# A change to a kernel

A Trainium2 kernel in Tile. Each change is traced through the code before it is run; then its result is given, and at the end why.

## The inputs

From the reference program:

~~~python
D_MODEL = 1024
BATCH = 1
SEQ = 256
DEPTH = 1
CHUNK = 64
LEFT_CHUNKS = 8
BAND = LEFT_CHUNKS + 1
N_HEADS = 16
HEAD_DIM = 64
D_ATTN = N_HEADS * HEAD_DIM
MAX_REL = 128
D_RNN = D_MODEL
N_RG_BLOCKS = 16
RG_BLOCK = D_RNN // N_RG_BLOCKS
CONV_W = 4
RG_C = 8.0
D_FF = ((8 * D_MODEL // 3 + 255) // 256) * 256
IN_COLS = 3 * D_ATTN + 2 * D_RNN + 2 * D_MODEL
EPS = 1e-6
NEG_INF = -1e30
DEPTH_2 = 2
N_A = DEPTH_2 // 2
N_B = DEPTH_2 - N_A
D_FF_2 = ((8 * D_MODEL // 3 + 127) // 128) * 128
FFN_RES_SCALE = 0.5
D_A = 2 * D_MODEL
CHUNK_2 = 128
SGU_GROUPS = 8
SGU_GROUP_DIM = D_A // SGU_GROUPS
SB_HEADS = 16
SB_HEAD_DIM = D_MODEL // SB_HEADS
SB_KV_HEADS = 4
SB_GROUP = SB_HEADS // SB_KV_HEADS
Q_BLOCK = 128
NORM_EPS = 1e-6
LN_EPS = 1e-5
_drawn_inputs = setup_inputs
def setup_inputs(seed=0):
    out = dict(first_inputs(seed))
    for name, value in second_inputs(seed + 1).items():
        if name != "x":
            out[name + "_2"] = value
    return out
def setup_inputs(seed=0):
    import zlib
    import numpy as np
    out = dict(_drawn_inputs(seed))
    spreads = {}
    factors = {'b_merge': 25.842,
     'conv_b': 3.2,
     'b_rg_r': 45.292,
     'b_rg_i': 30.01,
     'ffn_norm_2': 3.855,
     'mix_norm_2': 3.931,
     'a_ln_g_2': 32.289,
     'a_ln_b_2': 32.185,
     'a_b_s_2': 4.838,
     'kv_norm_2': 19.639,
     'final_norm_2': 8.295}
    for name, (base, spread) in spreads.items():
        noise = np.random.default_rng([zlib.crc32(name.encode()), seed]).standard_normal(out[name].shape)
        drawn = base * np.exp(spread * noise) if base else spread * noise
        out[name] = __import__('jax').numpy.asarray(drawn.astype(out[name].dtype))
    for name, factor in factors.items():
        out[name] = (out[name] * factor).astype(out[name].dtype)
    return out
~~~

## The kernel

This version passes the check below. Parts that the changes do not touch are left out, as marked.

~~~python
import numpy as np
import concourse.bacc as bacc
import concourse.bass as bass
import concourse.tile as tile
from concourse import mybir
from concourse.bass_utils import run_bass_kernel_spmd
from concourse.masks import make_identity
F32 = mybir.dt.float32
F32R = mybir.dt.float32r
BF16 = mybir.dt.bfloat16
AF = mybir.ActivationFunctionType
ALU = mybir.AluOpType
AX = mybir.AxisListType.X
PSUM = bass.MemoryType.PSUM
S = 256
D = 1024
FF = 2816
NJ = FF // 128
NEG = -1e30
NB = 8
LA = NB - 1
NRAW = 3
def ffn_plan(n):
    w, o = f"{n}_in", f"{n}_out"
    g = [[("K", w, kp, (0, NJ, 1, NJ + 1)) for kp in pair] for pair in ((0, 1), (2, 3))]
    for kind, i in ffn_order():
        if kind == "G":
            g.append([("A", w, i), ("A", w, NJ + i)])
        else:
            g.append([("R", o, 2 * i), ("R", o, 2 * i + 1)])
    return g
def ffn_order():
    seq, j, r = [("G", 2), ("G", 3), ("G", 4), ("R", 0)], 5, 1
    while j < NJ:
        for _ in range(2):
            if j < NJ:
                seq.append(("G", j))
                j += 1
        seq.append(("R", r))
        r += 1
    return seq + [("R", i) for i in range(r, NJ // 2)]
def kplan(w, cts):
    return [[("K", w, kp, cts) for kp in pair] for pair in ((0, 1), (2, 3))]
def aplan(w, cts):
    return [[("A", w, cts[i]), ("A", w, cts[i + 1])] for i in range(0, len(cts), 2)]
def rplan(w, n):
    return [[("R", w, i), ("R", w, i + 1)] for i in range(0, n, 2)]
# ... lines 48 to 53 left out
    g += kplan("w_in", (16, 17, 18, 19)) + kplan("w_in", (20, 21, 22, 23))
    g += aplan("w_in", (0, 8)) + rplan("rnn_out", 8)
    for j in range(1, 8):
        g += aplan("w_in", (j, 8 + j))
    g += rplan("attn_out", 8)
    g += kplan("w_o", (0, 1, 2, 3)) + kplan("w_o", (4, 5, 6, 7))
    g += ffn_plan("f0")
    g += ffn_plan("f1")
    for c in range(4):
        g += kplan("a_in", tuple(16 + 4 * c + i for i in range(4)))
    g += aplan("a_in", range(16)) + rplan("a_out", 16)
    g += ffn_plan("f2")
    g += ffn_plan("f3")
    g += kplan("kv", (0, 1, 2, 3))
    g += aplan("q2", range(8))
    o = [("K", "o2", kp, tuple(range(4 * half, 4 * half + 4))) for half, kp in O2_ORDER]
    g += [[o[i], o[i + 1]] for i in range(0, 8, 2)]
    g += ffn_plan("f4")
    return g
PLAN = make_plan()
PARAMS = [
    ("norm_mix_g", 8), ("conv_w", 32), ("conv_b", 8), ("b_r", 8), ("b_i", 8), ("lam", 8),
    ("b_merge", 16), ("norm_ffn_g", 8), ("final_norm_g", 8), ("ffn_norm", 32), ("mix_norm", 16),
    ("ln_g", 16), ("ln_b", 16), ("kv_norm", 8), ("final_norm", 8),
]
OFF = {}
NPAR = 0
for _n, _c in PARAMS:
    OFF[_n] = NPAR
    NPAR += _c
class Builder:
    def __init__(self, tc, dram, pools):
        self.tc, self.nc, self.dram = tc, tc.nc, dram
        self.cp, self.rawp, self.hlp, self.accp, self.wkp = pools
        self.ci = 0
        self.preps = 0
        self.loads = 0
        self.raw = {}
        self.hl = {}
        self.gens = []
        self.R = None
        self.rcol = None
    @property
    def gi(self):
        return self.ci // 2
    def take(self):
        h, l = self.hl.pop(self.ci)
        spec = PLAN[self.ci // 2][self.ci % 2]
        self.ci += 1
        return h, l, spec
    def sb(self, name, shape, dt=F32):
        return self.cp.tile(shape, dt, tag=name, name=name)
    def wk(self):
        return self.wkp.tile([128, 2, 256], F32, tag="wk", name="wk")
    def acc(self):
        return self.accp.tile([128, 2, 256], F32, tag="acc", name="acc")
    def load(self):
        g = self.loads
        if g >= len(PLAN):
            return
        self.loads += 1
        self.raw[g] = self.rawp.tile([128, 2048], F32, tag="raw", name="raw")
        self.nc.sync.dma_start(self.raw[g], self.dram["w"][g])
        if g == 4:
            self.nc.sync.dma_start(self.gw, self.dram["gates"])
    def prep(self, pieces=1):
        n = self.preps
        g, c = divmod(n, 2)
        if g >= len(PLAN):
            return
        self.preps += 1
        nc = self.nc
        raw = self.raw[g][:, c * 1024:(c + 1) * 1024]
        h = self.hlp.tile([128, 1024], F32R, tag="h", name="h")
        l = self.hlp.tile([128, 1024], F32R, tag="l", name="l")
        w = 1024 // pieces
        for i in range(pieces):
            s = slice(i * w, (i + 1) * w)
            nc.scalar.activation(h[:, s], raw[:, s], AF.Copy)
            nc.vector.tensor_tensor(l[:, s], raw[:, s], h[:, s].bitcast(F32), op=ALU.subtract)
        self.hl[n] = (h, l)
        if c == 1:
            del self.raw[g]
            if self.loads < g + 1 + NRAW:
                self.load()
    def spawn(self, gen):
        self.gens.append(gen)
    def start(self, gen):
        next(gen)
        self.gens.append(gen)
    def refill(self, most=2):
        ahead = LA if self.ci > 12 else 4
        for _ in range(most):
            if self.preps < self.ci + ahead:
                self.prep()
    def rounds(self, n=2):
        for _ in range(n):
            keep = []
            for g in self.gens:
                try:
                    next(g)
                    keep.append(g)
                except StopIteration:
                    pass
            self.gens = keep
    def drain(self):
        while self.gens:
            self.rounds(1)
    def group(self, kinds, emit, mid=None, end=None, fills=(2, 2)):
        g = self.gi
        assert tuple(c[0:2] for c in PLAN[g]) == kinds, (g, PLAN[g], kinds)
        for c, hook in ((0, mid), (1, end)):
            emit(c, *self.take())
            if hook:
                hook()
            self.rounds()
            self.refill(fills[c])
    def mm(self, out, lhsT, rhs, start, stop):
        self.nc.tensor.matmul(out, lhsT, rhs, start=start, stop=stop, skip_group_check=True)
    def mm3(self, out, wh, wl, xh, xl, start, stop):
        self.mm(out, wh, xh, start, False)
        self.mm(out, wh, xl, False, False)
        self.mm(out, wl, xh, False, stop)
    def pe_k(self, h, l, kp, xs, outs):
        XH, XL = xs
        order = [(kk, o) for kk in range(2) for o in range(4)]
        if kp == 3:
            order = [(kk, o) for o in range(4) for kk in range(2)]
        for kk, o in order:
            k = 2 * kp + kk
            s = slice(kk * 512 + o * 128, kk * 512 + o * 128 + 128)
            self.mm3(outs[o], h[:, s], l[:, s], XH[:, k, :], XL[:, k, :],
                     start=(k == 0 and o % 2 == 0), stop=(k == 7))
    def pe_a(self, h, l, xs, out, first):
        XH, XL = xs
        for k in range(8):
            s = slice(k * 128, k * 128 + 128)
            self.mm3(out, h[:, s], l[:, s], XH[:, k, :], XL[:, k, :], start=(first and k == 0), stop=(k == 7))
    def pe_r(self, h, l, zh, zl, accs, first, last):
        for o in range(8):
            s = slice(o * 128, o * 128 + 128)
            self.mm3(accs[o // 2][:, o % 2, :], h[:, s], l[:, s], zh, zl,
                     start=(first and o % 2 == 0), stop=last)
    def pe_nat(self, h, l, kp, xs, banks):
        XH, XL = xs
        for kk in range(2):
            k = 2 * kp + kk
            s = slice(kk * 512, kk * 512 + 512)
            for t in range(2):
                ts = slice(t * 128, t * 128 + 128)
                out = banks[t].rearrange("p a b -> p (a b)")
                self.mm(out, XH[:, k, ts], h[:, s], k == 0, False)
                self.mm(out, XH[:, k, ts], l[:, s], False, False)
                self.mm(out, XL[:, k, ts], h[:, s], False, k == 7)
    def par(self, name, i, n=1):
        return self.P[:, OFF[name] + i:OFF[name] + i + n]
    def split_h(self, p, src, g, xs):
        for f in range(2):
            k = 2 * p + f
            self.nc.scalar.activation(xs[0][:, k, :], src[p][:, f, :], AF.Copy, scale=self.par(*g(k)))
    def split_l(self, p, src, g, xs):
        for f in range(2):
            k = 2 * p + f
            self.nc.vector.scalar_tensor_tensor(
                xs[1][:, k, :], src[p][:, f, :], self.par(*g(k)), xs[0][:, k, :].bitcast(F32),
                op0=ALU.mult, op1=ALU.subtract)
    def squares(self, src, dst):
        nc = self.nc
        for p in range(4):
            nc.scalar.activation(dst[p], src[p], AF.Square)
        for p in range(1, 4):
            nc.vector.tensor_tensor(dst[0], dst[0], dst[p], op=ALU.add)
        nc.vector.tensor_tensor(dst[0][:, 0, :], dst[0][:, 0, :], dst[0][:, 1, :], op=ALU.add)
    def stat_mm(self, acc, st, col, first):
        for t in range(2):
            self.mm(st[:, 0, col + t:col + t + 1], acc[:, 0, t * 128:(t + 1) * 128], self.ones[:, 0:1], first and t == 0, True)
    def rpow(self, dst, src):
        self.nc.gpsimd.tensor_tensor(dst, src, self.mhalf[:, 0:src.shape[1]], op=ALU.pow)
    def bcast_mm(self, bank, half, col, start):
        for t in range(2):
            self.mm(bank[:, half, t * 128:(t + 1) * 128], col[:, t:t + 1].to_broadcast([128, 128]), self.ident,
                    start and t == 0, True)
    def stats_a(self, pool=None, kv=False):
        nc = self.nc
        self.st = (pool or self.acc)()
        self.R, self.rcol = (self.Rkv, self.rckv) if kv else (self.Rt, self.rc)
        self.stat_mm(self.sq[0], self.st, 0, True)
        nc.vector.tensor_scalar(self.v2, self.st[:, 0, 0:2], 1.0 / D, 1e-6, op0=ALU.mult, op1=ALU.add)
        self.rpow(self.rcol, self.v2)
    def stats_b(self):
        self.bcast_mm(self.st, 1, self.rcol, False)
        self.nc.scalar.activation(self.R, self.st[:, 1, :], AF.Copy)
    def Rpair(self):
        return self.R.unsqueeze(1).to_broadcast([128, 2, 256])
    def mulR(self, dst, bank):
        self.nc.vector.tensor_tensor(dst, bank, self.Rpair(), op=ALU.mult)
    def hl_split(self, src, zh, zl):
        self.nc.scalar.activation(zh, src, AF.Copy)
        self.nc.vector.tensor_tensor(zl, src, zh.bitcast(F32), op=ALU.subtract)
    def resid(self, p, bank, scale):
        if scale == 1.0:
            self.nc.vector.tensor_tensor(self.X[p], bank, self.X[p], op=ALU.add)
        else:
            self.nc.vector.scalar_tensor_tensor(self.X[p], bank, scale, self.X[p], op0=ALU.mult, op1=ALU.add)
    def setup(self):
        nc, dram = self.nc, self.dram
        self.P = self.sb("par", [128, 224])[:, 0:NPAR]
        self.X = [self.sb(f"x{p}", [128, 2, 256]) for p in range(4)]
        self.XS = (self.sb("xh", [128, 8, 256], F32R), self.sb("xl", [128, 8, 256], F32R))
        self.RR = [self.sb(f"rr{i}", [128, 8, 256], F32R) for i in range(4)]
        self.SA = self.sb("sa", [128, 2080])[:, 0:8 * 259]
        self.SL = {c: self.sb("s" + c, [128, 2048]) for c in "bcdfgh"}
        self.ident = self.sb("ident", [128, 128])
        self.ones = self.sb("ones", [128, 128])
        self.mhalf = self.sb("mhalf", [128, 2])
        self.Rt = self.sb("rt", [128, 256])
        self.R1 = self.sb("r1t", [128, 256])
        self.Rkv = self.sb("rkv", [128, 256])
        self.rckv = self.sb("rckv", [128, 16])[:, 0:2]
        self.v2 = self.sb("v2", [128, 2])
        self.rc = self.sb("rc", [128, 2])
        self.tiny = self.sb("tiny", [128, 1])
        self.c8 = self.sb("c8", [128, 8])
        self.nc8 = self.sb("nc8", [128, 8])
        self.half = self.sb("half", [128, 24])
        self.sq = self.view("b", 4)
        nc.scalar.dma_start(self.P, dram["par"])
        x_load = lambda p: nc.sync.dma_start(self.X[p], dram["x"][:, 2 * p:2 * p + 2, :])
        for f in range(2):
            nc.sync.dma_start(self.X[0][:, f, :], dram["x"][:, f, :])
        self.warm_up()
        for g in range(2):
            t = self.rawp.tile([128, 2048], F32, tag="raw", name="raw")
            for c in range(2):
# ... lines 288 to 300 left out
    def warm_up(self):
        nc = self.nc
        nc.vector.memset(self.SL["c"][:, 0:64], 0.0)
        junk = self.SL["c"][:, 0:64].bitcast(BF16)
        bank = self.wk()
        for _ in range(40):
            self.mm(bank[:, 0, 0:128], junk, junk, True, True)
        nc.scalar.preload_act_table_set("exp_and_others")
    def view(self, c, n):
        t = self.SL[c]
        w = 2048 // n
        return [t[:, i * w:(i + 1) * w].rearrange("p (a b) -> p a b", b=256) for i in range(n)]
    def start_k(self, kinds, outs, fills=((2, 2), (2, 2))):
        for gi in range(2):
            self.group(kinds, lambda c, h, l, s: self.pe_k(h, l, s[2], self.XS, outs), fills=fills[gi])
    def block1(self):
        nc, dram = self.nc, self.dram
        SA, SL, RR = self.SA, self.SL, self.RR
# ... lines 319 to 333 left out
        w = ("A", "w_in")
        b = [self.wk(), self.wk()]
        self.start_k((("K", "w_in"),) * 2, [b[0][:, 0, :], b[0][:, 1, :], b[1][:, 0, :], b[1][:, 1, :]])
        def xr_ev(bank, p):
            self.mulR(xr[:, 2 * p:2 * p + 2, 3:259], bank)
            yield
        def a_group(dst_ev, first=None, hold=False):
            bank = self.wk()
            self.group((w, w), lambda c, h, l, s: self.pe_a(h, l, self.XS, bank[:, c, :], c == 0), mid=first,
                       end=None if hold else lambda: self.spawn(dst_ev(bank)))
            return bank
        b.append(a_group(None, self.stats_a, hold=True))
        def first():
            self.stats_b()
            for p in range(3):
                self.spawn(xr_ev(b[p], p))
        a_group(lambda bk: xr_ev(bk, 3), first)
        self.spawn(self.lru(xr, xc, rt, it, gr, gb, ga, gw))
        def mul_ev(dst, p):
            def f(bank):
                self.mulR(dst[:, 2 * p:2 * p + 2, :], bank)
                yield
            return f
# ... lines 357 to 362 left out
        V = SL["c"].rearrange("p (t c) -> p t c", c=1024)
        for cg in range(2):
            banks = [self.wk(), self.wk()]
            def v_ev(banks=banks, cg=cg):
                for t in range(2):
                    nc.scalar.activation(V[:, t, cg * 512:(cg + 1) * 512], banks[t].rearrange("p a b -> p (a b)"),
                                         AF.Copy, scale=self.rcol[:, t:t + 1])
                    yield
# ... lines 371 to 375 left out
        PT = self.carve("b", 1024, 2, 384) + self.carve("d", 1536, 1, 384) + self.carve("f", 1536, 1, 384)
# ... lines 377 to 379 left out
        OH, OL = RR[2], RR[3]
        def att(j, bank, s_alloc, t_alloc):
# ... lines 382 to 391 left out
            for h in range(2):
                ps = s_alloc().rearrange("p a b -> p (a b)")
                sps.append(ps)
                r = slice(64 * h, 64 * h + 64)
                self.mm(ps[:, 0:128], q[r, 0, 0:128], q[r, 1, 0:128], True, True)
                self.mm(ps[:, 128:384], q[r, 0, 128:256], q[r, 1, :], False, True)
            ss = [sS[(2 * j + h) % 4] for h in range(2)]
            sm = [small[:, (2 * j + h) % 4, :] for h in range(2)]
            def bias_add(h):
                nc.vector.scalar_tensor_tensor(ss[h], sps[h][:, 0:384], 0.125, bt[:, h, :], op0=ALU.mult, op1=ALU.add)
            def maxes(h):
                nc.vector.tensor_reduce(sm[h][:, 0:1], ss[h][:, 0:128], AX, ALU.max, negate=True)
                nc.vector.tensor_reduce(sm[h][:, 1:2], ss[h][:, 128:384], AX, ALU.max, negate=True)
            def exps(h):
                nc.scalar.activation(ss[h][:, 0:128], ss[h][:, 0:128], AF.Exp, bias=sm[h][:, 0:1],
                                     accum_out=sm[h][:, 2:3])
                nc.scalar.activation(ss[h][:, 128:384], ss[h][:, 128:384], AF.Exp, bias=sm[h][:, 1:2],
                                     accum_out=sm[h][:, 3:4])
            def norm(h):
                nc.vector.reciprocal(sm[h][:, 4:6], sm[h][:, 2:4])
                nc.vector.tensor_scalar(ss[h][:, 0:128], ss[h][:, 0:128], sm[h][:, 4:5], None, op0=ALU.mult)
                nc.scalar.activation(ss[h][:, 128:384], ss[h][:, 128:384], AF.Copy, scale=sm[h][:, 5:6])
# ... lines 414 to 437 left out
            yield
            ob = self.wk()
            for kt in range(2):
                for h in range(2):
                    r = slice(64 * h, 64 * h + 64)
                    hc = slice((2 * j + h) * 64, (2 * j + h) * 64 + 64)
                    self.mm(ob[r, 0, kt * 128:256], V[:, kt, hc], pts[h][:, kt * 256:kt * 128 + 256], kt == 0, kt == 1)
            self.hl_split(ob[:, 0, :], OH[:, j, :], OL[:, j, :])
            yield
        def qk_group(j):
            pool = self.wk if j in (0, 6, 7) else self.acc
            bank = self.wk()
            self.group((w, w), lambda c, h, l, s: self.pe_a(h, l, self.XS, bank[:, c, :], c == 0),
                       end=lambda: self.start(att(j, bank, pool, pool)),
                       fills=(0, 2))
# ... lines 453 to 458 left out
        def yb_ev():
            for p in range(4):
                sl = slice(2 * p, 2 * p + 2)
                nc.vector.scalar_tensor_tensor(gb[:, sl, :], gb[:, sl, :], 1.0, accs[p], op0=ALU.add, op1=ALU.mult)
                if p % 2:
                    yield
# ... lines 465 to 468 left out
        MH, ML = RR[0], RR[1]
        for r in range(3):
            self.group((("R", "attn_out"),) * 2,
                       lambda c, h, l, s: self.pe_r(h, l, OH[:, s[2], :], OL[:, s[2], :], accs2, s[2] == 0, False))
        def merge(p):
            sl = slice(2 * p, 2 * p + 2)
            nc.vector.scalar_tensor_tensor(ga[:, sl, :], ga[:, sl, :], 1.0, accs2[p], op0=ALU.add, op1=ALU.mult)
            nc.vector.tensor_tensor(ga[:, sl, :], ga[:, sl, :], gb[:, sl, :], op=ALU.add)
            nc.scalar.activation(MH[:, sl, :], ga[:, sl, :], AF.Copy)
        def merge_l(p):
            sl = slice(2 * p, 2 * p + 2)
            nc.vector.tensor_tensor(ML[:, sl, :], ga[:, sl, :], MH[:, sl, :].bitcast(F32), op=ALU.subtract)
# ... lines 481 to 483 left out
        for half in range(2):
            b = [self.wk(), self.wk()]
            outs = [b[0][:, 0, :], b[0][:, 1, :], b[1][:, 0, :], b[1][:, 1, :]]
            def fin(b=b, half=half):
                for i in range(2):
                    p = 2 * half + i
                    self.resid(p, b[i], 0.5)
                    self.split_h(p, self.X, gf, self.XS)
                for i in range(2):
                    self.split_l(2 * half + i, self.X, gf, self.XS)
# ... lines 494 to 498 left out
    def carve(self, c, off, n, w):
        return [self.SL[c][:, off + i * w:off + (i + 1) * w] for i in range(n)]
    def lru(self, xr, xc, rt, it, gr, gb, ga, gw):
        nc, P = self.nc, self.par
        SA, SL, RR = self.SA, self.SL, self.RR
        A2 = SA[:, 0:2048]
        def conv(k):
            nc.scalar.activation(xc[:, k, :], xr[:, k, 0:256], AF.Identity, bias=P("conv_b", k), scale=P("conv_w", k))
            for j in range(1, 4):
                nc.vector.scalar_tensor_tensor(xc[:, k, :], xr[:, k, j:j + 256], P("conv_w", 8 * j + k), xc[:, k, :],
                                               op0=ALU.mult, op1=ALU.add)
        def c_const():
            lam = P("lam", 0, 8)
            t = self.sb("lamt", [128, 4, 8])
            ng, u, q, s = (t[:, i, :] for i in range(4))
            nc.vector.tensor_scalar(ng, lam, -1.0, None, op0=ALU.mult)
            nc.vector.tensor_tensor(u, ng, lam, op=ALU.max)
            nc.scalar.activation(u, u, AF.Exp, scale=-1.0)
            nc.vector.tensor_scalar(q, u, 2.0, None, op0=ALU.add)
            nc.vector.reciprocal(q, q)
            nc.vector.tensor_tensor(s, u, q, op=ALU.mult)
            nc.vector.tensor_tensor(q, s, s, op=ALU.mult)
            nc.vector.tensor_scalar(u, q, 1.0 / 15, 1.0 / 13, op0=ALU.mult, op1=ALU.add)
            for d in (11, 9, 7, 5, 3, 1):
                nc.vector.tensor_tensor(u, u, q, op=ALU.mult)
                nc.vector.tensor_scalar(u, u, 1.0 / d, None, op0=ALU.add)
            nc.vector.tensor_tensor(u, u, s, op=ALU.mult)
            nc.vector.tensor_scalar(ng, ng, 0.0, None, op0=ALU.max)
            nc.vector.scalar_tensor_tensor(u, u, 2.0, ng, op0=ALU.mult, op1=ALU.add)
            nc.vector.tensor_scalar(self.c8, u, 8.0, None, op0=ALU.mult)
            nc.vector.tensor_scalar(self.nc8, u, -8.0, None, op0=ALU.mult)
        c_const()
        nc.vector.tensor_scalar(self.half[:, 0:8], P("b_i", 0, 8), 0.5, None, op0=ALU.mult)
        nc.vector.tensor_scalar(self.half[:, 8:24], P("b_merge", 0, 16), 0.5, None, op0=ALU.mult)
        yield
        for k in range(4):
            conv(k)
            yield
            yield
        for p in range(4):
            banks = [self.acc(), self.acc()]
            for wi in range(2):
                for f in range(2):
                    self.mm(banks[wi][:, f, :], gw[:, wi * 8 + 2 * p + f, :], xc[:, 2 * p + f, :], f == 0, True)
            if p < 2:
                conv(2 * p + 4)
            yield
            for f in range(2):
                k = 2 * p + f
                nc.scalar.activation(rt[:, k, :], banks[0][:, f, :], AF.Sigmoid, bias=P("b_r", k))
            yield
            if p < 2:
                conv(2 * p + 5)
            yield
            for f in range(2):
                k = 2 * p + f
                nc.scalar.activation(it[:, k, :], banks[1][:, f, :], AF.Tanh, bias=self.half[:, k:k + 1], scale=0.5)
            yield
            sl = slice(2 * p, 2 * p + 2)
            nc.vector.scalar_tensor_tensor(it[:, sl, :], it[:, sl, :], 1.0, xc[:, sl, :], op0=ALU.add, op1=ALU.mult)
        yield
        tt, aa = xc, rt
        for k in range(8):
            nc.scalar.activation(tt[:, k, :], rt[:, k, :], AF.Tanh, scale=self.c8[:, k:k + 1])
            if k % 2:
                yield
        for k in range(8):
            nc.scalar.activation(aa[:, k, :], rt[:, k, :], AF.Exp, scale=self.nc8[:, k:k + 1])
            if k % 2:
                yield
        for i in range(2):
            s = slice(i * 1024, (i + 1) * 1024)
            nc.scalar.activation(A2[:, s], SL["c"][:, s], AF.Square)
            yield
            nc.vector.scalar_tensor_tensor(SL["b"][:, s], A2[:, s], 1.0, SL["b"][:, s], op0=ALU.add, op1=ALU.mult)
            yield
        for i in range(2):
            s = slice(i * 1024, (i + 1) * 1024)
            nc.scalar.activation(SL["b"][:, s], SL["b"][:, s], AF.Sqrt, bias=self.tiny)
            yield
            nc.vector.scalar_tensor_tensor(SL["d"][:, s], SL["d"][:, s], 0.5, SL["b"][:, s], op0=ALU.mult, op1=ALU.mult)
            yield
        hh = A2.rearrange("p (a b) -> p a b", b=256)
        for k in range(8):
            nc.vector.tensor_tensor_scan(hh[:, k, :], aa[:, k, :], it[:, k, :], 0.0, op0=ALU.mult, op1=ALU.add)
            if k % 2:
                sl = slice(k - 1, k + 1)
# ... lines 586 to 599 left out
    def tail_group(self, name, ks, zf, accs, fin, fin_l):
# ... lines 601 to 604 left out
        for p in range(4):
            for o in (2 * p, 2 * p + 1):
                for i, k in enumerate(ks):
                    s = slice(o * 128, o * 128 + 128)
                    zh, zl = zf(k)
                    self.mm3(accs[p][:, o % 2, :], hl[i][0][:, s], hl[i][1][:, s], zh, zl, start=False, stop=(i == 1))
            fin(p)
            if p:
                fin_l(p - 1)
        fin_l(3)
        self.rounds(1)
        self.refill()
    def ffn(self, n, fin, fin_l, stats=None, nat=False, more=None):
        nc = self.nc
        a, r = ("A", f"{n}_in"), ("R", f"{n}_out")
        HH, HL = self.RR[0], self.RR[1]
        tmp = [self.SA[:, i * 512:(i + 1) * 512].rearrange("p (a b) -> p a b", b=256) for i in range(4)]
        def ev(j, bank):
            t = tmp[j % 4]
            self.mulR(t, bank)
            yield
            nc.scalar.activation(t[:, 0, :], t[:, 0, :], AF.Silu)
            yield
            if nat:
                nc.vector.scalar_tensor_tensor(t[:, 1, :], t[:, 0, :], 0.5, t[:, 1, :], op0=ALU.mult, op1=ALU.mult)
            else:
                nc.vector.tensor_tensor(t[:, 1, :], t[:, 0, :], t[:, 1, :], op=ALU.mult)
            yield
            self.hl_split(t[:, 1, :], HH[:, j % 8, :], HL[:, j % 8, :])
            yield
        b = [self.wk(), self.wk()]
        self.start_k((("K", f"{n}_in"),) * 2, [b[0][:, 0, :], b[0][:, 1, :], b[1][:, 0, :], b[1][:, 1, :]],
                     ((2, 2), (0, 0)) if more else ((2, 2), (2, 2)))
        sa, sbb = stats or (self.stats_a, self.stats_b)
        def first():
            sbb()
            for j in range(3):
                self.spawn(ev(j, b[j]))
        accs = None
        for kind, i in ffn_order():
            if kind == "G":
                bank = self.wk()
                if i == 2:
                    b.append(bank)
                self.group((a, a), lambda c, h, l, s: self.pe_a(h, l, self.XS, bank[:, c, :], c == 0),
                           mid={2: sa, 3: first}.get(i), fills=(0, 1) if more and i < 4 else (2, 2),
                           end=more if i == 2 else lambda: self.spawn(ev(i, bank)))
            elif i < NJ // 2 - 1:
                if accs is None:
                    accs = self.ffn_accs(nat)
                self.group((r, r), lambda c, h, l, s: (self.pe_rn if nat else self.pe_r)(
                    h, l, HH[:, s[2] % 8, :], HL[:, s[2] % 8, :], accs, not nat and s[2] == 0, False))
        zf = lambda k: (HH[:, k % 8, :], HL[:, k % 8, :])
        if nat:
            self.tail_nat(f"{n}_out", (NJ - 2, NJ - 1), zf, accs, fin)
        else:
            self.tail_group(f"{n}_out", (NJ - 2, NJ - 1), zf, accs, lambda p: fin(p, accs[p]), fin_l)
    def ffn_accs(self, nat):
        accs = [self.acc() for _ in range(4)]
        if nat:
            for b in range(4):
                t, cg = divmod(b, 2)
                for i in range(4):
                    k = 4 * cg + i
                    self.mm(accs[b][:, i // 2, (i % 2) * 128:(i % 2) * 128 + 128],
                            self.X[k // 2][:, k % 2, t * 128:(t + 1) * 128], self.ident, i == 0, False)
        return accs
    def pe_rn(self, h, l, zh, zl, accs, first, last, banks=range(4)):
        for b in banks:
            t, cg = divmod(b, 2)
            out = accs[b].rearrange("p a b -> p (a b)")
            s, ts = slice(cg * 512, cg * 512 + 512), slice(t * 128, t * 128 + 128)
            self.mm(out, zh[:, ts], h[:, s], first, False)
            self.mm(out, zh[:, ts], l[:, s], False, False)
            self.mm(out, zl[:, ts], h[:, s], False, last)
    def tail_nat(self, name, ks, zf, accs, fin):
        g = self.gi
        assert [c[:3] for c in PLAN[g]] == [("R", name, k) for k in ks]
        hl = [self.take()[:2] for c in range(2)]
        self.rounds(1)
        for b in range(4):
            for i, k in enumerate(ks):
                self.pe_rn(hl[i][0], hl[i][1], *zf(k), accs, False, i == 1, (b,))
            fin(b, accs[b])
    def boundary(self, scale, g, xs=None):
        xs = xs or self.XS
        def fin(p, bank):
            self.resid(p, bank, scale)
            self.split_h(p, self.X, g, xs)
        def fin_l(p):
            self.split_l(p, self.X, g, xs)
        return fin, fin_l
    def block2(self):
        nc, dram, P = self.nc, self.dram, self.par
        SA, SL, RR = self.SA, self.SL, self.RR
        XG = self.view("c", 4)
        def fin(p, bank):
            self.resid(p, bank, 1.0)
            for f in range(2):
                k = 2 * p + f
                nc.vector.tensor_scalar(XG[p][:, f, :], self.X[p][:, f, :], P("final_norm_g", k), None, op0=ALU.mult)
            self.split_h(p, XG, lambda k: ("ffn_norm", k), self.XS)
        def fin_l(p):
            self.split_l(p, XG, lambda k: ("ffn_norm", k), self.XS)
        self.ffn("f0", fin, fin_l)
        sq2 = self.view("d", 4)
        self.squares(self.X, self.sq)
        self.squares(XG, sq2)
        r1c = self.sb("r1c", [128, 2])
        s2 = self.sb("s2", [128, 4])
        def early():
            self.st = self.acc()
            self.R, self.rcol = self.Rt, self.rc
            self.stat_mm(self.sq[0], self.st, 0, True)
            nc.vector.tensor_scalar(self.v2, self.st[:, 0, 0:2], 1.0 / D, 1e-6, op0=ALU.mult, op1=ALU.add)
            self.rpow(r1c, self.v2)
        def sa():
            st2 = self.acc()
            self.stat_mm(sq2[0], st2, 2, True)
            nc.vector.tensor_tensor(s2[:, 2:4], st2[:, 0, 2:4], r1c, op=ALU.mult)
            nc.vector.tensor_tensor(s2[:, 2:4], s2[:, 2:4], r1c, op=ALU.mult)
            nc.vector.tensor_scalar(s2[:, 2:4], s2[:, 2:4], 1.0 / D, 1e-6, op0=ALU.mult, op1=ALU.add)
            self.rpow(s2[:, 0:2], s2[:, 2:4])
            nc.vector.tensor_tensor(self.rc, s2[:, 0:2], r1c, op=ALU.mult)
        def sbb():
            self.stats_b()
            st1 = self.acc()
            self.bcast_mm(st1, 0, r1c, True)
            nc.scalar.activation(self.R1, st1[:, 0, :], AF.Copy)
            def mat():
                for _ in range(24):
                    yield
                for p in range(4):
                    nc.vector.tensor_tensor(self.X[p], XG[p], self.R1.unsqueeze(1).to_broadcast([128, 2, 256]),
                                            op=ALU.mult)
                    yield
                    yield
            self.spawn(mat())
        fin, fin_l = self.boundary(0.5, lambda k: ("mix_norm", k))
        self.ffn("f1", fin, fin_l, stats=(early, sbb), more=sa)
        self.squares(self.X, self.sq)
        fin, fin_l = self.boundary(1.0, lambda k: ("ffn_norm", 8 + k))
        self.sgu(fin, fin_l)
        self.squares(self.X, self.sq)
        KX = (RR[2], RR[3])
        fin, fin_l = self.boundary(0.5, lambda k: ("ffn_norm", 16 + k))
        self.ffn("f2", fin, fin_l)
        self.squares(self.X, self.sq)
        def kv_split():
            for p in range(4):
                self.split_h(p, self.X, lambda k: ("kv_norm", k), KX)
                yield
                self.split_l(p, self.X, lambda k: ("kv_norm", k), KX)
                yield
        def sb3():
            self.stats_b()
            self.spawn(kv_split())
        fin, fin_l = self.boundary(0.5, lambda k: ("mix_norm", 8 + k))
        self.ffn("f3", fin, fin_l, stats=(lambda: self.stats_a(kv=True), sb3))
        self.squares(self.X, self.sq)
        Kt = SL["c"][:, 0:512].rearrange("p (a b) -> p a b", b=256)
        Vt = SL["c"][:, 512:1024].rearrange("p (t c) -> p t c", c=256)
        kb, vb = self.acc(), self.acc()
        def kv_emit(c, h, l, s):
            kp = s[2]
            XH, XL = KX
            for kk in range(2):
                k = 2 * kp + kk
                for o in range(2):
                    sl = slice(kk * 512 + o * 128, kk * 512 + o * 128 + 128)
                    self.mm3(kb[:, o, :], h[:, sl], l[:, sl], XH[:, k, :], XL[:, k, :], k == 0 and o == 0, k == 7)
                sl = slice(kk * 512 + 256, kk * 512 + 512)
                for t in range(2):
                    ts = slice(t * 128, t * 128 + 128)
                    self.mm(vb[:, t, :], XH[:, k, ts], h[:, sl], k == 0 and t == 0, False)
                    self.mm(vb[:, t, :], XH[:, k, ts], l[:, sl], False, False)
                    self.mm(vb[:, t, :], XL[:, k, ts], h[:, sl], False, k == 7)
        for gi in range(2):
            self.group((("K", "kv"),) * 2, kv_emit)
        def kv_ev(R=self.R, rcol=self.rcol):
            nc.vector.tensor_tensor(Kt, kb, R.unsqueeze(1).to_broadcast([128, 2, 256]), op=ALU.mult)
            for t in range(2):
                nc.scalar.activation(Vt[:, t, :], vb[:, t, :], AF.Copy, scale=rcol[:, t:t + 1])
            yield
# ... lines 789 to 794 left out
        self.ss = self.sb("ss", [128, 2, 2])
        self.ffn("f4", self.final_bank, None, nat=True)
        assert not self.gens
    def final_bank(self, b, bank):
# ... lines 799 to 817 left out
    def sgu(self, fin, fin_l):
        nc, dram, P = self.nc, self.dram, self.par
        SA, SL, RR = self.SA, self.SL, self.RR
# ... lines 821 to 833 left out
        def row_sums():
            nc.gpsimd.dma_start(bs, dram["bs"].partition_broadcast(128))
            wsf = ws.rearrange("p g t -> p (g t)")
            bk = [self.wk().rearrange("p a b -> p (a b)") for _ in range(2)]
            for i in range(2):
                self.mm(bk[i], self.ones, wsf[:, i * 512:(i + 1) * 512], True, True)
            for i in range(2):
                nc.scalar.activation(rs[:, i * 512:(i + 1) * 512], bk[i], AF.Copy)
# ... lines 842 to 855 left out
                nc.vector.bn_stats(st6[:, t, cg, :], vg[t][:, sl])
            yield
            if cg == 3:
                for t in range(2):
                    nc.vector.bn_aggr(mv[:, t, :], st6[:, t, :, :])
                nc.vector.tensor_scalar(self.v2, mv[:, :, 1:2].rearrange("p a b -> p (a b)"), 1e-5, None, op0=ALU.add)
                self.rpow(rstd, self.v2)
                yield
                for q in range(4):
                    s = slice(q * 512, (q + 1) * 512)
                    for t in range(2):
                        nc.vector.tensor_scalar(vg[t][:, s], vg[t][:, s], mv[:, t, 0:1], rstd[:, t:t + 1],
                                                op0=ALU.subtract, op1=ALU.mult)
                    yield
        for cg in range(4):
            banks = [self.acc(), self.acc()]
            for gi in range(2):
                def mid():
                    if cg == 0 and gi == 0:
                        return
                    if cg == 1 and gi == 0:
                        self.stats_b()
                        self.spawn(row_sums())
                self.group((("K", "a_in"),) * 2, lambda c, h, l, s: self.pe_nat(h, l, s[2], self.XS, banks), mid=mid)
            if cg == 0:
                self.stats_a(self.wk)
            self.spawn(v_ev(banks, cg))
        a = ("A", "a_in")
        def u_ev(bank, p):
            d = u[p // 4][:, 2 * (p % 4):2 * (p % 4) + 2, :]
            self.mulR(d, bank)
            yield
            nc.scalar.activation(d, d, AF.Gelu_apprx_tanh)
            yield
        UH, UL = (RR[0], RR[1]), (RR[2], RR[3])
        def mix(p):
            bank = self.wk()
            for f in range(2):
                c = 2 * p + f
                for t in range(2):
                    self.mm(bank[:, f, t * 128:(t + 1) * 128], vg[t][:, c * 128:(c + 1) * 128], ws[:, p, :],
                            f == 0 and t == 0, True)
            yield
            d = tmp[p % 2]
            for f in range(2):
                c = 2 * p + f
                nc.vector.scalar_tensor_tensor(
                    d[:, f, :].rearrange("p (n t) -> p n t", t=128), bank[:, f, :].rearrange("p (n t) -> p n t", t=128),
                    P("ln_g", c), e1[:, c, :].unsqueeze(1).to_broadcast([128, 2, 128]), op0=ALU.mult, op1=ALU.add)
            uu = u[p // 4][:, 2 * (p % 4):2 * (p % 4) + 2, :]
            nc.vector.tensor_tensor(d, d, uu, op=ALU.mult)
            i = 2 * (p % 4)
            self.hl_split(d, UH[p // 4][:, i:i + 2, :], UL[p // 4][:, i:i + 2, :])
            yield
        for p in range(8):
            bank = self.wk()
            def end():
                self.spawn(u_ev(bank, p))
                if p >= 2:
                    self.spawn(mix(p - 2))
            self.group((a, a), lambda c, h, l, s: self.pe_a(h, l, self.XS, bank[:, c, :], c == 0), end=end)
        accs = [self.acc() for _ in range(4)]
        for r in range(7):
            def mid2():
                if r < 2:
                    self.spawn(mix(6 + r))
            self.group((("R", "a_out"),) * 2,
                       lambda c, h, l, s: self.pe_r(h, l, UH[s[2] // 8][:, s[2] % 8, :], UL[s[2] // 8][:, s[2] % 8, :],
                                                    accs, s[2] == 0, False), mid=mid2)
        self.drain()
        self.tail_group("a_out", (14, 15), lambda k: (UH[1][:, k % 8, :], UL[1][:, k % 8, :]), accs,
                        lambda p: fin(p, accs[p]), fin_l)
    def stick(self, Kt, Vt, fin, fin_l):
        nc = self.nc
        SL, RR = self.SL, self.RR
        q = SL["d"].rearrange("p (a b) -> p a b", b=256)
        flat = lambda t: t.rearrange("p a b -> p (a b)")
        two = lambda c: [v.rearrange("p (h c) -> p h c", h=2) for v in self.carve(c, 0, 2, 768)]
        t1, sp, ex = two("f"), two("g"), two("h")
        sh, sl = ([flat(r)[:, i * 1024:(i + 1) * 1024].rearrange("p (h c) -> p h c", h=2) for i in range(2)]
                  for r in RR[2:4])
        OH, OL = RR[0], RR[1]
        a = ("A", "q2")
        mask2 = self.maskb.unsqueeze(1).to_broadcast([128, 2, 128])
        ends = lambda v, w: v.rearrange("p (b t) -> p b t", t=128)[:, 0:w:w - 1, :]
        rows = [slice(64 * h, 64 * h + 64) for h in range(2)]
        zs = {}
        def scores(T):
            kp, i = T // 4, T % 2
            pool = self.acc if T % 3 == 1 else self.wk
            z = zs[T] = [flat(pool()) for _ in range(2)]
            for h, r in enumerate(rows):
                self.mm(z[h][:, 0:256], Kt[r, kp, 0:128], q[r, T, :], True, False)
            for h, r in enumerate(rows):
                self.mm(z[h][:, 256:384], Kt[r, kp, 128:256], q[r, T, 128:256], False, False)
            for h in range(2):
                self.mm(ends(z[h][:, 0:384], 3), self.identb, mask2, False, False)
            for h in range(2):
                nc.scalar.activation(t1[i][:, h, :], z[h][:, 0:384], AF.Abs)
            nc.scalar.activation(t1[i], t1[i], AF.Exp, scale=-1.0)
            nc.scalar.activation(t1[i], t1[i], AF.Ln, bias=1.0)
        def softplus(T):
            i, z = T % 2, zs[T]
            for h in range(2):
                nc.vector.scalar_tensor_tensor(sp[i][:, h, :], z[h][:, 0:384], 0.0, t1[i][:, h, :], op0=ALU.max, op1=ALU.add)
            nc.vector.tensor_copy(sh[i][:, :, 128:512], sp[i])
            nc.vector.tensor_tensor(sl[i][:, :, 128:512], sp[i], sh[i][:, :, 128:512].bitcast(F32), op=ALU.subtract)
        def sums(T):
            i, z = T % 2, zs[T]
            for n, s in enumerate((sh[i], sl[i])):
                for h in range(2):
                    self.mm(z[h][:, 0:384], self.ntri, s[:, h, 128:512], False, False)
                for h in range(2):
                    self.mm(z[h][:, 0:256].rearrange("p (b t) -> p b t", t=128), self.nones, ends(s[:, h, :], 4),
                            False, n == 1)
            for h in range(2):
                nc.scalar.activation(ex[i][:, h, :], z[h][:, 0:384], AF.Exp)
        def values(T):
            kp, i = T // 4, T % 2
            ob = zs[T][0][:, 0:256]
            for kt in range(2):
                for h, r in enumerate(rows):
                    hc = slice((2 * kp + h) * 64, (2 * kp + h) * 64 + 64)
                    self.mm(ob[r, kt * 128:256], Vt[:, kt, hc], ex[i][:, h, kt * 256:kt * 128 + 256], kt == 0, kt == 1)
            nc.scalar.activation(OH[:, T, :], ob, AF.Copy)
        def values_l(T):
            ob = zs.pop(T)[0][:, 0:256]
            nc.vector.tensor_tensor(OL[:, T, :], ob, OH[:, T, :].bitcast(F32), op=ALU.subtract)
        def q_ev(bank, p):
            nc.vector.scalar_tensor_tensor(q[:, 2 * p:2 * p + 2, :], bank, 0.125, self.Rpair(), op0=ALU.mult, op1=ALU.mult)
            yield
        self.stats_a(self.wk)
        at = lambda f, T: f(T) if 0 <= T < 8 else None
        ob = [None, None]
        wo = [None, None]
        def q_work(T):
# ... lines 992 to 994 left out
            for half in range(2):
                for k in range(4 * half, 4 * half + 4):
                    s = slice(k * 128, k * 128 + 128)
                    self.mm3(ob[0][:, T % 2, :], h[:, s], l[:, s], self.XS[0][:, k, :], self.XS[1][:, k, :],
                             start=(T % 2 == 0 and k == 0), stop=(k == 7))
                if half and T % 2:
                    self.spawn(q_ev(ob[0], T // 2))
                    self.rounds(1)
# ... lines 1003 to 1005 left out
        def o_work(half, kp):
            h, l, spec = self.take()
            assert spec[:3] == ("K", "o2", kp)
            if kp == 0:
                wo[half] = [self.acc(), self.acc()] if half == 0 else [self.wk(), self.wk()]
            for kk in range(2):
                k = 2 * kp + kk
                for o in range(4):
                    s = slice(kk * 512 + o * 128, kk * 512 + o * 128 + 128)
                    self.mm3(wo[half][o // 2][:, o % 2, :], h[:, s], l[:, s], OH[:, k, :], OL[:, k, :],
                             start=(k == 0 and o % 2 == 0), stop=(k == 7))
                if kk and kp == 3:
                    for i in range(2):
                        fin(2 * half + i, wo[half][i])
# ... lines 1020 to 1024 left out
        def steps():
            for T in range(8):
                yield from q_work(T)
            for half, kp in O2_ORDER:
                yield from o_work(half, kp)
# ... lines 1030 to 1049 left out
    def stick_consts(self):
# ... lines 1051 to 1053 left out
        t = [self.SL["g"][:, i * 128:(i + 1) * 128] for i in range(2)]
        self.identb = self.sb("identb", [128, 128], BF16)
        self.maskb = self.sb("maskb", [128, 128], BF16)
        nc.gpsimd.memset(t[0], -1.0)
        nc.vector.tensor_copy(self.nones, t[0])
        make_identity(nc, self.identb)
        nc.gpsimd.affine_select(out=t[1], in_=t[0], pattern=[[-1, 128]], compare_op=ALU.is_ge, fill=0.0,
                                base=0, channel_multiplier=1)
# ... lines 1062 to 1065 left out
def build(tc, dram):
    with tc.manual_schedule(), \
            tc.tile_pool(name="const", bufs=1) as cp, \
            tc.tile_pool(name="raw", bufs=NRAW) as rawp, \
            tc.tile_pool(name="hl", bufs=NB) as hlp, \
            tc.tile_pool(name="accp", bufs=4, space=PSUM) as accp, \
            tc.tile_pool(name="wkp", bufs=4, space=PSUM) as wkp:
# ... lines 1073 to 1078 left out
def stick_order():
    cols = []
    for T in range(8):
        kp, t = divmod(T, 4)
        for h in (2 * kp * 4 + t, (2 * kp + 1) * 4 + t):
            cols.extend(range(h * 64, h * 64 + 64))
    return np.array(cols)
# ... lines 1086 to 1109 left out
def lay_params(i):
    src = {
        "norm_mix_g": i["norm_mix_g"], "conv_w": i["conv_w"], "conv_b": i["conv_b"], "b_r": i["b_rg_r"],
        "b_i": i["b_rg_i"], "lam": i["rg_lambda"], "b_merge": i["b_merge"], "norm_ffn_g": i["norm_ffn_g"],
        "final_norm_g": i["final_norm_g"], "ffn_norm": i["ffn_norm_2"], "mix_norm": i["mix_norm_2"],
        "ln_g": i["a_ln_g_2"], "ln_b": i["a_ln_b_2"], "kv_norm": i["kv_norm_2"], "final_norm": i["final_norm_2"],
    }
    return np.ascontiguousarray(
        np.concatenate([np.asarray(src[n]).reshape(c, 128) for n, c in PARAMS], 0).T)
def lay_bias(table):
    t = np.arange(128)
    d0 = t[:, None] - t[None, :]
    d1 = d0 + 128
    idx = np.concatenate([d0, d1, d0], 1)
    idx = np.clip(idx, -128, 128) + 128
    b = np.asarray(table)[:, idx]
    return np.ascontiguousarray(b.reshape(8, 2, 128, 384).transpose(0, 2, 1, 3))
def lay_gates(wr, wi):
    out = np.zeros((128, 16, 128), np.asarray(wr).dtype)
    for n, w in enumerate((np.asarray(wr), np.asarray(wi))):
        for k in range(8):
            out[0:64, n * 8 + k, 0:64] = w[2 * k]
            out[64:128, n * 8 + k, 64:128] = w[2 * k + 1]
    return out
def lay_tokens(x):
    return np.ascontiguousarray(np.asarray(x).reshape(S, 8, 128).transpose(2, 1, 0))
def kernel(**inputs):
# ... lines 1137 to 1146 left out
    }
    nc = bacc.Bacc("TRN2", target_bir_lowering=False, num_devices=1)
    dram = {n: nc.dram_tensor(n, a.shape, mybir.dt.from_np(a.dtype), kind="ExternalInput").ap()
            for n, a in arrays.items()}
    dram["out"] = nc.dram_tensor("out", (S, D), F32, kind="ExternalOutput").ap()
# ... lines 1152 to 1156 left out
~~~

## The check

Each version is built for the chip and then run in the instruction-level simulator with its race detector on. The run must end, and the outputs must be finite and agree with the reference within bounds. A version can fail by a data race, a semaphore race, a deadlock, NaN or inf, wrong values, a read of memory that it has not written, or a refusal by the build. The simulator fills memory that was never written with NaN and refuses most reads of bytes that still belong to an earlier tile. Tile gives a tile its slot at its first write; tiles of one tag take their slots in the order in which the code first writes them, while other ready work may be reordered; a deadlock over slots is found when the kernel is built.

## Change 1, to the kernel above

~~~diff
--- before.py
+++ after.py
@@ -93,6 +93,7 @@
         self.gens = []
         self.R = None
         self.rcol = None
+        self.due = False
     @property
     def gi(self):
         return self.ci // 2
@@ -186,6 +187,9 @@
                      start=(k == 0 and o % 2 == 0), stop=(k == 7))
     def pe_a(self, h, l, xs, out, first):
         XH, XL = xs
+        if first and self.due:
+            self.nudge(out[:, 0:32])
+            self.due = False
         for k in range(8):
             s = slice(k * 128, k * 128 + 128)
             self.mm3(out, h[:, s], l[:, s], XH[:, k, :], XL[:, k, :], start=(first and k == 0), stop=(k == 7))
@@ -233,6 +237,8 @@
         for t in range(2):
             self.mm(bank[:, half, t * 128:(t + 1) * 128], col[:, t:t + 1].to_broadcast([128, 128]), self.ident,
                     start and t == 0, True)
+    def nudge(self, out):
+        self.mm(out, self.identb[0:64, :], self.identb[0:64, 0:32], False, True)
     def stats_a(self, pool=None, kv=False):
         nc = self.nc
         self.st = (pool or self.acc)()
@@ -242,6 +248,7 @@
         self.rpow(self.rcol, self.v2)
     def stats_b(self):
         self.bcast_mm(self.st, 1, self.rcol, False)
+        self.nudge(self.st[:, 0, 64:96])
         self.nc.scalar.activation(self.R, self.st[:, 1, :], AF.Copy)
     def Rpair(self):
         return self.R.unsqueeze(1).to_broadcast([128, 2, 256])
@@ -540,6 +547,7 @@
             for wi in range(2):
                 for f in range(2):
                     self.mm(banks[wi][:, f, :], gw[:, wi * 8 + 2 * p + f, :], xc[:, 2 * p + f, :], f == 0, True)
+            self.due = p == 3
             if p < 2:
                 conv(2 * p + 4)
             yield
@@ -644,6 +652,7 @@
         for kind, i in ffn_order():
             if kind == "G":
                 bank = self.wk()
+                self.due = i == 5
                 if i == 2:
                     b.append(bank)
                 self.group((a, a), lambda c, h, l, s: self.pe_a(h, l, self.XS, bank[:, c, :], c == 0),
@@ -730,6 +739,7 @@
             self.stats_b()
             st1 = self.acc()
             self.bcast_mm(st1, 0, r1c, True)
+            self.nudge(st1[:, 1, 0:32])
             nc.scalar.activation(self.R1, st1[:, 0, :], AF.Copy)
             def mat():
                 for _ in range(24):
@@ -895,6 +905,8 @@
                 for t in range(2):
                     self.mm(bank[:, f, t * 128:(t + 1) * 128], vg[t][:, c * 128:(c + 1) * 128], ws[:, p, :],
                             f == 0 and t == 0, True)
+            if p == 7:
+                self.nudge(self.wk()[:, 0, 0:32])
             yield
             d = tmp[p % 2]
             for f in range(2):
~~~

### Trace

1. Hunks in order.
   - `__init__`: adds `self.due = False`.
   - `pe_a`: if `first and self.due`, calls `nudge(out[:, 0:32])` before the k loop. `out` is half 0 of a `wk` bank.
   - `nudge`: one matmul with `identb[0:64, :]` stationary and `identb[0:64, 0:32]` moving, start False, stop True. It has K=64, M=128, N=32.
   - `stats_b`: nudge into `st[:, 0, 64:96]`.
   - `lru`: `self.due = p == 3`.
   - `ffn`: `self.due = i == 5`.
   - `sbb`: nudge into `st1[:, 1, 0:32]`.
   - `mix`: for p == 7, nudge into a new `wk` tile, columns 0:32 of half 0.

2. Operand legality. Both operands are bf16 in SBUF at partition 0, and the output is fp32 on 128 partitions, 128 bytes wide, inside one bank. `scores` already multiplies `identb` by a bf16 mask into an fp32 bank. Rows 0-63 overlap the 0-127 of the neighbouring matmuls, so these are not disjoint row tiles running side by side. The operands are legal.

3. Who writes `identb` before the first nudge? `make_identity(nc, self.identb)` stands in `stick_consts`, on its own `const` tag, so nothing recycles it. The call to `stick_consts` is in left-out lines, so its position relative to block1's first `stats_b` cannot be read. No finding is rested on it.

4. `stats_b`: does the extra write spoil the statistics? `stat_mm(..., 0, True)` starts with `first and t == 0`, which clears the bits of the whole bank in all four quadrants. It then writes columns 0 and 1. `bcast_mm` with start False writes columns 256-511. Columns 64-95 have clear bits, so the nudge overwrites and reads nothing. The activation reads only `st[:, 1, :]`. The `kv`, `early` and `wk` variants all run the same opening `stat_mm`. This closes.

5. `sbb`: `bcast_mm(st1, 0, r1c, True)` clears the bank first and writes columns 0-255. The nudge goes to columns 256-287, with clear bits, so it overwrites. `R1` reads half 0. This closes.

6. `ffn`, trip i == 5. `bank = self.wk()`, `due` becomes True, and c == 0 calls `pe_a` with `first` True. The nudge is now the first write of this tile, and it has start False. What do the bits say there? The `wkp` pool has 4 slots. This ffn has already written `b[0]`, `b[1]`, then banks 2, 3 and 4: five tiles, so every slot has an earlier owner. Such an owner began with start True on half 0, as in `start=(first and k == 0)` or `k == 0 and o % 2 == 0`, over columns 0-255. Its columns 0-31 therefore have set bits on all quadrants.

7. The Trainium skill's PSUM page says a matmul without the first flag adds where the bit is set, and that VectorE and ScalarE accesses do not change bits. Evacuating the earlier tile through `mulR` therefore leaves them set. The nudge must read the old fp32 values of columns 0-31 to add to them. Those bytes still hold the previous tile's data, and the new tile has written none of them.

8. Does the later start=True rescue it? Numerically yes: the k == 0 matmul clears the bank's bits and overwrites columns 0-255, so no wrong value reaches `mulR`. The read at the nudge has already happened by then, and the check refuses a read of bytes still belonging to an earlier tile.

9. `lru`: after p == 3 the flag is True until the next `pe_a` with `first`. In block1 the `qk_group` calls use fresh `wk` banks after many earlier ones, so the same stale accumulate may occur there first. Some consuming group lines are left out. If none consumed it, ffn's `due = i == 5` resets it at i == 2. The ffn site does not depend on this.

10. `mix`, p == 7: `self.nudge(self.wk()[:, 0, 0:32])` is the only write to that tile, with start False and no clearing matmul at all. The slot was held by earlier `u_ev` or `mix` banks with set bits, so the same stale add occurs. Nobody reads the result, and the tile frees after one instruction, so no slot cycle is seen.

11. Ordering: nudge and group matmuls are on one TensorE queue, where the PSUM page says writes land in issue order. Tile supplies the waits on the old tile's readers. No race appears.

12. Ranking: the nudges in steps 4 and 5 land in cleared columns and are harmless. Those in `pe_a` and `mix` open a recycled bank by accumulating. That is met on every schedule in the first ffn at the latest, possibly earlier in block1. The final numbers would be unaffected, so the forecast is a refused read of another tile's PSUM data; the remaining doubt is whether that accumulate is counted as a read.

Verdict before the run: it reads memory that it has not written, or goes out of bounds (chance of passing: 27 in 100).

### Result

The version read memory that it had not written, or went out of bounds.

~~~text
RuntimeError: Attempt to read data for psum tensor wk_956 (id: 21) accessed memory that's potentially conflicting with
  - wk_645 (line 108, 
~~~

## Trying a fix

Steps 6, 7 and 10 found this: wk_956 is the newly opened bank, wk_645 the earlier owner, allocated at line 108, the return in `wk`. The cut message does not say which nudge ran, so both `pe_a` and `mix` need a bit-clearing first write.

~~~diff
--- before.py
+++ after.py
@@ -189,5 +189,5 @@
         XH, XL = xs
         if first and self.due:
-            self.nudge(out[:, 0:32])
+            self.nudge(out[:, 0:32], True)
             self.due = False
         for k in range(8):
@@ -238,6 +238,6 @@
             self.mm(bank[:, half, t * 128:(t + 1) * 128], col[:, t:t + 1].to_broadcast([128, 128]), self.ident,
                     start and t == 0, True)
-    def nudge(self, out):
-        self.mm(out, self.identb[0:64, :], self.identb[0:64, 0:32], False, True)
+    def nudge(self, out, start=False):
+        self.mm(out, self.identb[0:64, :], self.identb[0:64, 0:32], start, True)
     def stats_a(self, pool=None, kv=False):
         nc = self.nc
@@ -907,5 +907,5 @@
                             f == 0 and t == 0, True)
             if p == 7:
-                self.nudge(self.wk()[:, 0, 0:32])
+                self.nudge(self.wk()[:, 0, 0:32], True)
             yield
             d = tmp[p % 2]
~~~

With start True the nudge clears its bank's bits in all four quadrants and overwrites, so nothing old is added. In `pe_a` the k == 0 matmul then clears and overwrites again. The nudges in `stats_b` and `sbb` keep start False, because their banks are already cleared. No tile is added. What remains is a later fault hidden so far, such as the extra unread `wk` tile in `mix`; this looks unlikely. Chance of passing: 88 in 100.

The patched version passed the check.

The pass confirms that start True at these two sites ends the refused read; it does not tell which site raised it, nor was the patched version run on a chip. The patch cures the fault and keeps all the nudges, giving up only start False at two of them. By the printed lines a True inside `nudge` should also do, though that was not run: in `stats_b` and `sbb` it clears bits, and no printed line accumulates there afterwards.

## Why change 1 failed

The rule is the one on the Trainium skill's PSUM page: a matmul without the first flag adds wherever an earlier matmul left the written-bit set. Before the change, `pe_a` opened its bank with the k == 0 matmul, start True, and `mix` had no second tile.

On a chip, the printed lines give no wrong value from this: in `pe_a` the k == 0 matmul has `start` True and overwrites the columns, and in `mix` nothing reads the tile.

The trace in hindsight. Steps 6 and 7 decided it, and the recount holds: `b[0]`, `b[1]` and the banks for 2, 3 and 4 make five tiles before i == 5, against four slots. Step 10 found the second site.

Step 12's doubt, whether the accumulate counts as a read, is settled by the message. Steps 3 and 9 left open what the left-out lines hold: where `stick_consts` is called and which call of `pe_a` consumes the `lru` flag stay unprinted. The finding of steps 4 and 5 agrees with the pass, since the patched version keeps start False in `stats_b` and `sbb`.

To carry over. When a matmul is added as the first write of a recycled PSUM tile, check that its start flag is True, even if its result is overwritten or never read. With `skip_group_check`, as here, a start False matmul overwrites and reads nothing once one with start True in the same tile has cleared the written-bits of those columns in every quadrant that it writes, and no matmul has set them since.
